# A change to a kernel

A Trainium2 kernel in Tile. Each change is traced through the code before it is run; then its result is given, and at the end why.

## The inputs

From the reference program:

~~~python
D_MODEL = 1024
BATCH = 1
SEQ = 512
DEPTH = 1
CHUNK = 64
EPS = 1e-6
NEG_INF = -1e30
ATT_HEADS = 8
ATT_HEAD_DIM = 64
ATT_WIDTH = ATT_HEADS * ATT_HEAD_DIM
LEFT_CHUNKS = 8
BAND_CHUNKS = LEFT_CHUNKS + 1
BAND = BAND_CHUNKS * CHUNK
REL_MAX = 128
REL_BUCKETS = (CHUNK - 1) + REL_MAX + 1
SSM_WIDTH = D_MODEL - ATT_WIDTH
SSM_GROUP = 16
SSM_GROUPS = SSM_WIDTH // SSM_GROUP
SSM_STATE = 64
MIX_WIDTH = ATT_WIDTH + SSM_WIDTH
IN_WIDTH = 3 * ATT_WIDTH + SSM_WIDTH
MEM_LEN = 256
MEM_HEADS = 4
MEM_HEAD_DIM = D_MODEL // MEM_HEADS
PEER_HEADS = 8
PEER_KEYS = 128
PEER_EXPERTS = PEER_KEYS * PEER_KEYS
PEER_TOPK = 16
PEER_QDIM = 256
PEER_BLOCK = 128
DEPTH_2 = 2
SSD_HEAD_DIM = 64
SSD_INNER = D_MODEL
SSD_HEADS = SSD_INNER // SSD_HEAD_DIM
SSD_GROUPS = 2
SSD_STATE = 128
SSD_CONV = 4
SSD_CHUNK = 128
SSD_XBC = SSD_INNER + 2 * SSD_GROUPS * SSD_STATE
MLA_HEADS = D_MODEL // 128
MLA_NOPE = 128
MLA_ROPE = 64
MLA_V = 128
MLA_Q_LORA = D_MODEL // 2
MLA_QBLOCK = 128
def setup_inputs(seed=0):
    out = dict(first_inputs(seed))
    for name, value in second_inputs(seed + 1).items():
        if name != "x":
            out[name + "_2"] = value
    return out
def setup_inputs(seed=0):
    import zlib
    import numpy as np
    out = dict(_drawn_inputs(seed))
    spreads = {}
    factors = {'att_q_g': 2.762,
     'ssm_lam_re': 33.251,
     'ssm_b_glu': 6.856,
     'norm_mem_g': 8.0,
     'norm_memkv_g': 7.022,
     'mem_q_g': 8.0,
     'mem_k_g': 8.0,
     'norm1_g_2': 3.117,
     'ssd_conv_b_2': 8.0,
     'ssd_d_2': 64.0,
     'ssd_norm_g_2': 23.997,
     'mla_q_norm_g_2': 8.0,
     'mla_kv_norm_g_2': 8.0,
     'gdn_norm_g_2': 8.0,
     'norm2_g_2': 2.867,
     'final_norm_g_2': 7.945}
    for name, (base, spread) in spreads.items():
        noise = np.random.default_rng([zlib.crc32(name.encode()), seed]).standard_normal(out[name].shape)
        drawn = base * np.exp(spread * noise) if base else spread * noise
        out[name] = jnp.asarray(drawn.astype(out[name].dtype))
    for name, factor in factors.items():
        out[name] = (out[name] * factor).astype(out[name].dtype)
    return out
~~~

## The kernel

This version passes the check below. Parts that the changes do not touch are left out, as marked.

~~~python
import math
from itertools import chain, islice
from contextlib import ExitStack, nullcontext
import numpy as np
import concourse.bacc as bacc
import concourse.bass as bass
import concourse.tile as tile
from concourse import mybir
from concourse.bass_utils import run_bass_kernel_spmd
F32 = mybir.dt.float32
F32R = mybir.dt.float32r
I32 = mybir.dt.int32
U32 = mybir.dt.uint32
AF = mybir.ActivationFunctionType
OP = mybir.AluOpType
AX = mybir.AxisListType
PSUM = bass.MemoryType.PSUM
DRAM = bass.MemoryType.DRAM
NEG = -1e30
P = 128
T = 512
EPS = 1e-6
def f32(ap):
    return ap.bitcast(F32)
def interleave(gens, width):
    gens, live = iter(gens), []
    while True:
        if len(live) < width:
            live += [g for g in [next(gens, None)] if g is not None]
        if not live:
            return
        live = [g for g in live if next(g, live) is not live]
        yield
def lockstep(gens, width):
    for _ in interleave(gens, width):
        pass
class Builder:
    def __init__(self, tc, d, ctx):
        self.tc, self.nc, self.d = tc, tc.nc, d
        self.n = 0
        self.home = {}
        self.rush = False
        self.turn, self.three = 0, True
        self.sb = ctx.enter_context(tc.tile_pool(name="sb", bufs=1))
        self.pp = ctx.enter_context(tc.tile_pool(name="pp", bufs=1, space=PSUM))
        self.dr = ctx.enter_context(tc.tile_pool(name="dr", bufs=1, space=DRAM))
        self.consts()
    def t(self, shape, dt=F32, tag=None, bufs=1, pool=None):
        self.n += 1
        name = f"{tag or 'u'}_{self.n}"
        pool = pool or self.home.get(tag) or self.sb
        return pool.tile(list(shape), dt, name=name, tag=tag or name, bufs=bufs)
    def w2(self, dt=F32):
        return self.t([P, T], dt, "w2", 8)
    def wg(self, dt=F32):
        return self.t([P, T], dt, "wg", 6)
    def small(self, shape, dt=F32):
        n = int(np.prod(shape[1:]))
        size, bufs = next(x for x in ((16, 38), (64, 8), (128, 5)) if n <= x[0])
        full = self.t([P, size], dt, f"sm{size}", bufs)
        ap = full[: shape[0], :n]
        if len(shape) == 3:
            ap = ap.rearrange("p (a b) -> p a b", b=shape[2])
        return ap
    def psg(self):
        self.turn = (self.turn + 1) % 3
        if self.turn == 0 and self.three:
            return self.t([P, T], F32, "o", 1, self.pp)
        return self.t([P, T], F32, "g", 2, self.pp)
    def pss(self):
        return self.t([P, T], F32, "s", 5, self.pp)
# ... lines 72 to 89 left out
    def rsqrt(self, out, x, scale, eps):
        nc, shape = self.nc, list(x.shape)
        v = self.small(shape)
        nc.vector.tensor_scalar(v, x, float(scale), float(eps), op0=OP.mult, op1=OP.add)
        sh = self.small(shape, I32)
        nc.vector.tensor_scalar(sh, v.bitcast(I32), 1, None, op0=OP.logical_shift_right)
        y = self.small(shape)
        nc.vector.tensor_scalar(y.bitcast(I32), sh, -1, 0x5F3759DF, op0=OP.mult, op1=OP.add)
        for i in range(3):
            a = self.small(shape)
            nc.vector.tensor_tensor(a, y, y, op=OP.mult)
            b = self.small(shape)
            nc.vector.scalar_tensor_tensor(b, a, -0.5, v, op0=OP.mult, op1=OP.mult)
            y2 = out if i == 2 else self.small(shape)
            nc.vector.scalar_tensor_tensor(y2, b, 1.5, y, op0=OP.add, op1=OP.mult)
            y = y2
    def split(self, src, H, L):
        nc = self.nc
        nc.scalar.activation(H, src, AF.Copy)
        nc.vector.tensor_tensor(L, src, f32(H), op=OP.subtract)
    def hl(self, tag, bufs=8, n=T, pool=None):
        return tuple(self.t([P, T], F32R, tag + k, bufs, pool)[:, :n] for k in "HL")
    def weight(self, ap, kc, tag="w", bufs=2, pool=None):
        nc = self.nc
        r = self.t([P, 8, P], F32, "wr", 3)[:, :kc]
        nc.sync.dma_start(r, ap)
        H, L = (self.t([P, 8, P], F32R, tag + k, bufs, pool)[:, :kc] for k in "HL")
        with self.tc.high_priority() if self.rush else nullcontext():
            self.split(r, H, L)
        return H, L
    def mm3(self, ps, wH, wL, xs, start=True, stop=True):
        nc = self.nc
        n = len(xs)
        for k, (xH, xL) in enumerate(xs):
            s, e = start and k == 0, stop and k == n - 1
            nc.tensor.matmul(ps, wH[:, k], xH, start=s, stop=False)
            nc.tensor.matmul(ps, wH[:, k], xL, start=False, stop=False)
            nc.tensor.matmul(ps, wL[:, k], xH, start=False, stop=e)
    def gemm(self, ap, xs, n=T, ps=None):
        H, L = ap if isinstance(ap, tuple) else self.weight(ap, len(xs))
        ps = self.psg()[:, :n] if ps is None else ps
        self.mm3(ps, H, L, xs)
        return ps
    def colsum(self, ps, acc, n=T):
        for tb in range(n // P):
            self.nc.tensor.matmul(ps[:, tb:tb + 1], acc[:, tb * P:(tb + 1) * P],
                                  self.ones[:, :1], start=True, stop=True)
    def rowbc(self, ps, col, n=T):
        nb = n // P
        self.nc.tensor.transpose(ps[:nb, :P], col, self.ident)
        x = self.parts[0]
        self.parts.reverse()
        self.split2(ps[:nb, :P], x)
        for tb in range(nb):
            self.nc.tensor.matmul(ps[:, tb * P:(tb + 1) * P], self.eye[:, tb:tb + 1].to_broadcast([P, P]), x, start=True, stop=True)
    def split2(self, src, x):
        n = src.shape[0]
        self.split(src, x[:n], x[32:32 + n])
    def sumsq(self, srcs, n=T, w2=None):
        nc = self.nc
        acc = self.t([P, T], F32, "acc", 1)[:, :n]
        for i, s in enumerate(srcs):
            if i == 0:
                nc.scalar.activation(acc, s, AF.Square)
            else:
                q = (w2 or self.w2)()[:, :n]
                nc.scalar.activation(q, s, AF.Square)
                nc.vector.tensor_tensor(acc, acc, q, op=OP.add)
        return acc
    def rstd_rows(self, srcs, width, eps=EPS, n=T, w2=None, pss=None):
        pss = pss or self.pss
        acc = self.sumsq(srcs, n, w2)
        cs = pss()
        self.colsum(cs, acc, n)
        r = self.small([P, n // P])
        self.rsqrt(r, cs[:, :n // P], 1.0 / width, eps)
        ps = pss()[:, :n]
        self.rowbc(ps, r, n)
        return ps
    def rstd_tile(self, srcs, width, eps=EPS, out=None):
        acc = self.sumsq(srcs)
        cs, ps = self.pss(), self.pss()
        self.colsum(cs, acc)
        r = self.small([P, T // P])
        self.rsqrt(r, cs[:, :T // P], 1.0 / width, eps)
        self.rowbc(ps, r)
        out = acc if out is None else out
        self.nc.scalar.copy(out, ps)
        return out
    def gain_split(self, srcs, gains, tiles):
        nc, out = self.nc, []
        for s, g in zip(srcs, gains):
            H, L = tiles()
            nc.scalar.activation(H, s, AF.Copy, scale=g)
            nc.vector.scalar_tensor_tensor(L, s, g, f32(H), op0=OP.mult, op1=OP.subtract)
            out.append((H, L))
        return out
    def norm_split(self, srcs, gains, width, tag, eps=EPS, n=T, bufs=8, pool=None, w2=None, pss=None, rs=None):
        nc = self.nc
        ps = self.rstd_rows(srcs, width, eps, n, w2, pss) if rs is None else rs
        out = []
        for s, g in zip(srcs, gains):
            v = (w2 or self.w2)()[:, :n]
            nc.vector.scalar_tensor_tensor(v, s, g, ps, op0=OP.mult, op1=OP.mult)
            H, L = self.hl(tag, bufs, n, pool)
            self.split(v, H, L)
            out.append((H, L))
        return out
    def transpose4(self, ps, src, n=T):
        for tb in range(n // P):
            self.nc.tensor.transpose(ps[:, tb * P:(tb + 1) * P], src[:, tb * P:(tb + 1) * P],
                                     self.ident)
    def causal_probs(self, score, masks, scale, pTs):
        nc = self.nc
        n = [(i + 1) * P for i in range(4)]
        order = (3, 0, 2, 1)
        R2 = range(2)
        def blocks(tile):
            made = [{} for _ in R2]
            def at(h, i):
                t = {3: 0, 0: 1, 2: 1, 1: 2}[i]
                if t not in made[h]:
                    made[h][t] = tile()
                x = made[h][t]
                return {3: x, 0: x[:, :P], 2: x[:, P:], 1: x[:, :2 * P]}[i]
            return at
        ps, s, pt = blocks(self.pss), blocks(self.w2), blocks(self.pss)
# ... lines 217 to 235 left out
        for h in R2:
            for i in order:
                self.transpose4(pt(h, i), s(h, i), n[i])
                for k in range(i + 1):
                    nc.scalar.copy(pTs[h][k][:, (i - k) * P:(i - k + 1) * P], pt(h, i)[:, k * P:(k + 1) * P])
            yield
    def prob_tiles(self, pool, bufs):
        t = self.t([P, 10 * P], F32, "pT", bufs, pool)
        return [t[:, o * P:(o + 4 - k) * P] for k, o in enumerate((0, 4, 7, 9))]
def fm(w):
    K, N = w.shape
    return w.reshape(K // 128, 128, N // 128, 128).transpose(2, 1, 0, 3)
def cols(v):
    return v.reshape(-1, 128).T
def layout(x):
    f = lambda n: np.asarray(x[n])
    g = lambda n: np.asarray(x[n])[0]
    o = {}
    o["xT"] = f("x")[0].T.reshape(8, 128, 512)
    o["w_in"] = fm(g("w_in"))
    o["vec1"] = np.concatenate(
        [cols(g("norm_mix_g")), np.tile(g("att_q_g"), 2)[:, None], np.tile(g("att_k_g"), 2)[:, None],
# ... lines 258 to 261 left out
    o["bias"] = g("rel_bias")[:, np.clip(p + 384 - m, -63, 128) + 63]
    a = lambda n: g(n).reshape(16, 2, 64).transpose(1, 2, 0).reshape(128, 16)
    o["s5v"] = np.concatenate(
        [a("ssm_lam_re"), a("ssm_lam_im"),
         np.repeat(g("ssm_log_step").reshape(16, 2).T, 64, 0)], 1)
    b = lambda v: v.reshape(16, 2, 64, 16).transpose(1, 2, 0, 3).reshape(128, 256)
    o["s5m"] = np.concatenate(
        [b(g("ssm_b_re")), b(g("ssm_b_im")), b(g("ssm_c_re").transpose(0, 2, 1)),
         b(g("ssm_c_im").transpose(0, 2, 1))], 1)
    o["s5d"] = np.broadcast_to(g("ssm_d")[None], (16, 32, 16))
    o["w_glu"] = fm(g("ssm_w_glu"))
    o["w_out"] = fm(g("w_out"))
    o["memT"] = f("mem")[0].T.reshape(8, 128, 256)
    for n in "qkvo":
        o["w_mem_" + n] = fm(g("w_mem_" + n))
    o["w_pq"] = fm(g("w_peer_q"))
    o["keys"] = g("peer_keys").reshape(16, 128, 128).transpose(2, 0, 1)
    o["pu"] = g("peer_u").reshape(128, 128, 8, 128).transpose(0, 3, 2, 1)
    o["pv"] = g("peer_v").reshape(128, 128, 1024)
    o["pos"] = f("positions_2")
    inv = np.float32(10000.0) ** (-np.arange(0, 64, 2, dtype=np.float32) / np.float32(64))
    o["inv"] = np.tile(inv.astype(np.float32), 4)[:, None]
    w = f("w_in_2")
    parts = [fm(l) for l in w[:, :, 0:2560]]
    parts2 = [fm(l) for l in w[:, :, 2576:3344]]
    misc = [fm(np.concatenate([l[:, 3344:3408], l[:, 2560:2576], l[:, 6480:6496],
                               np.zeros((1024, 32), l.dtype)], 1)) for l in w]
    parts3 = [fm(l) for l in w[:, :, 3408:6480]]
    gates = [fm(l) for l in w[:, :, 6496:9568]]
    o["w_in2"] = np.stack([np.concatenate(z, 0) for z in zip(parts, parts2, misc, parts3, gates)])
    uq = f("mla_w_uq_2").reshape(2, 512, 8, 192)
    uq = np.concatenate([uq[..., :128].reshape(2, 512, 1024), uq[..., 128:].reshape(2, 512, 512)], 2)
    o["w_uq2"] = np.stack([fm(l) for l in uq])
    ukv = f("mla_w_ukv_2").reshape(2, 256, 8, 2, 128).transpose(0, 1, 3, 2, 4).reshape(2, 256, 2048)
    o["w_ukv2"] = np.stack([fm(l) for l in ukv])
    o["w_o2"] = np.stack([np.stack([fm(l) for l in f(n)], 0) for n in
                          ("w_ssd_out_2", "w_mla_out_2", "w_gdn_out_2", "w_out_2")], 1)
    o["w_up2"] = np.stack([fm(l) for l in f("w_up_2")])
    o["w_dn2"] = np.stack([np.stack([fm(l[i * 1024:(i + 1) * 1024]) for i in range(4)])
                           for l in f("w_down_2")])
    v2 = []
    for l in range(2):
        h = lambda n: f(n)[l]
        v2.append(np.concatenate(
# ... lines 306 to 308 left out
            + [cols(c) for c in h("ssd_conv_w_2")] + [cols(c) for c in h("gdn_conv_w_2")], 1))
    o["vec2"] = np.stack(v2)
    o["row2"] = np.stack([np.broadcast_to(np.concatenate(
        [f("ssd_dt_bias_2")[l], f("gdn_dt_bias_2")[l], f("ssd_a_log_2")[l], f("gdn_a_log_2")[l]])[None],
        (128, 48)) for l in range(2)])
    o["fin"] = cols(f("final_norm_g_2"))
    return {k: np.ascontiguousarray(v) for k, v in o.items()}
V_MIX, V_QG, V_KG, V_AO, V_SO, V_BG, V_NM, V_NKV, V_MQ, V_MK, V_NP = 0, 8, 9, 10, 14, 18, 22, 30, 38, 40, 42
def exp_precise(B, out, x):
    nc, s = B.nc, list(x.shape)
    v = B.small(s)
    nc.vector.tensor_scalar(v, x, -87.0, 88.0, op0=OP.max, op1=OP.min)
# ... lines 321 to 340 left out
def pieces(x, bits, n):
    out = []
    for _ in range(n - 1):
        e = math.floor(math.log2(abs(x)))
        q = 2.0 ** (e - bits + 1)
        c = math.floor(x / q) * q
        out.append(c)
        x -= c
    return out + [x]
TWO_PI = pieces(2 * math.pi, 7, 4)
def reduce_angle(B, x, tmp):
    nc = B.nc
    n = tmp()
    nc.vector.tensor_scalar(n, x, 1.0 / (2 * math.pi), 12582912.0, op0=OP.mult, op1=OP.add)
    nc.vector.tensor_scalar(n, n, -12582912.0, None, op0=OP.add)
    r = x
    for c in TWO_PI:
        r2 = tmp()
        nc.vector.scalar_tensor_tensor(r2, n, -c, r, op0=OP.mult, op1=OP.add)
        r = r2
    return r
PI_F = float(np.nextafter(np.float32(math.pi), np.float32(0)))
def sin_cos(B, x, tmp):
# ... lines 364 to 375 left out
    return s, c
def cmul(B, or_, oi, ar, ai, br, bi, t, neg_i=False):
    v = B.nc.vector
    x, y = t(), t()
# ... lines 380 to 389 left out
class S5:
    def __init__(self, B, pool):
        self.B, self.pool = B, pool
# ... lines 393 to 439 left out
    def matrices(self, q):
        B, nc, pool = self.B, self.B.nc, self.pool
        t = lambda shape, tag, bufs=1: B.t(shape, F32, tag, bufs, pool)
        G = slice(4 * q, 4 * q + 4)
# ... lines 444 to 448 left out
        dec, er, ei = t([P, 4, 64], "dec", 2), t([P, 4, 64], "rotr", 2), t([P, 4, 64], "roti", 2)
# ... lines 450 to 489 left out
        pss = [B.pss() for _ in range(2)]
# ... lines 491 to 507 left out
    def run(self, u, mats, outer):
        B, nc, pool = self.B, self.B.nc, self.pool
        t = lambda shape, tag, bufs=1: B.t(shape, F32, tag, bufs, pool)
        dec, er, ei, car, cai, inj, toep = mats
        ud = B.t([8, 16, 8, 64], F32, "ud", 2, B.dr)
        nc.sync.dma_start(ud.rearrange("g c s j -> (g c) (s j)"), u)
        U = t([P, 8, 64], "U", 1)
# ... lines 515 to 518 left out
        ps = B.pss().rearrange("p (k g j) -> p k g j", k=2, g=4)
# ... lines 520 to 525 left out
        wr, wi = t([P, 4, 64], "w", 2), t([P, 4, 64], "w", 2)
# ... lines 527 to 543 left out
        pss = [B.pss() for _ in range(2)]
# ... lines 545 to 562 left out
def glu(B, yt, xs, vec):
    nc = B.nc
    hb = B.small([P, 4])
    nc.vector.tensor_scalar(hb, vec[:, V_BG:V_BG + 4], 0.5, None, op0=OP.mult)
    for n in range(4):
        ps = B.gemm(B.d["w_glu"][n], xs)
        th = B.w2()
        nc.scalar.activation(th, ps, AF.Tanh, bias=hb[:, n:n + 1], scale=0.5)
        nc.vector.scalar_tensor_tensor(yt[n], th, 1.0, yt[n], op0=OP.add, op1=OP.mult)
def glu_norm(B, yt, vec):
    ps = B.rstd_rows(yt, 512, 4 * EPS)
    out = []
    for n in range(4):
        v = B.w2()
        B.nc.vector.scalar_tensor_tensor(v.rearrange("p (j s) -> p s j", s=8),
                                         yt[n].rearrange("p (s j) -> p s j", s=8),
                                         vec[:, V_SO + n:V_SO + n + 1],
                                         ps.rearrange("p (s j) -> p s j", s=8), op0=OP.mult, op1=OP.mult)
        H, L = B.hl("x")
        B.split(v, H, L)
        out.append((H, L))
    return out
def attention_pair(B, qT, kT, vt, j, out, pool):
    nc = B.nc
    R2 = range(2)
    biases = []
    for h in R2:
        bias = B.t([P, T], F32, "bias", 2, pool)
        nc.sync.dma_start(bias, B.d["bias"][2 * j + h])
        nc.vector.memset(bias[0:64, 448:512], NEG)
        biases.append(bias)
    pTs = [B.prob_tiles(pool, 2) for _ in R2]
    yield
    def score(pss, i):
        for h in R2:
            lo = 64 * h
            nc.tensor.matmul(pss[h], qT[lo:lo + 64, i * P:(i + 1) * P], kT[lo:lo + 64, :(i + 1) * P],
                             start=True, stop=True)
    yield from B.causal_probs(score, biases, 1.0, pTs)
    for k in range(4):
        for h in R2:
            lo = 64 * h
            n = 64 * (2 * j + h)
            nc.tensor.matmul(out[lo:lo + 64, k * P:], vt[:, k, n:n + 64], pTs[h][k], start=k == 0, stop=k == 3)
def mixers(B, vec, memory, new_h):
    nc, tc = B.nc, B.tc
    w = B.d["w_in"]
    with tc.tile_pool(name="mixers", bufs=1) as pool:
        hm = B.t([P, 2], F32, "hm", 1, pool)
        nc.vector.memset(hm, 0.0)
        nc.vector.memset(hm[0:64, 0:1], 1.0)
        nc.vector.memset(hm[64:128, 1:2], 1.0)
        sel = B.t([P, 2, P], F32R, "sel", 1, pool)
        nc.vector.tensor_copy(sel.rearrange("p a (b d) -> p (a b) d", d=64),
                              f32(B.eye)[:, 0:4].unsqueeze(2).to_broadcast([P, 4, 64]))
        xq = [B.t([P, T], F32, "qk", 8, pool) for _ in range(8)]
        for k in range(8):
            nc.sync.dma_start(xq[k], B.d["xT"][k])
        xs = B.gain_split(xq, [vec[:, V_MIX + k:V_MIX + k + 1] for k in range(8)], lambda: B.hl("x"))
        rs = B.rstd_tile(xq, 1024, out=B.t([P, T], F32, "rs", 1, pool))
        yt, kv, att, pairs = [], [], [], []
        def ssm(p5):
            s5 = S5(B, p5)
            us = []
            for n in range(4):
                ps = B.gemm(w[12 + n], xs)
                u = B.t([P, T], F32, "u4", 5, pool)
                nc.vector.tensor_tensor(u.rearrange("p (s j) -> p s j", s=8), ps.rearrange("p (j s) -> p s j", s=8),
                                        rs.rearrange("p (j s) -> p s j", s=8), op=OP.mult)
                us.append(u)
            yield
            mats = []
            def prepare():
                for n in range(4):
                    while len(yt) < n - 1:
                        yield
                    mats.append((yield from s5.matrices(n)))
            def run():
                for n in range(4):
                    while len(mats) <= n:
                        yield
                    yt.append((yield from s5.run(us[n], mats[n], pool)))
            yield from interleave([prepare(), run()], 2)
        qg = B.t([P, 1], F32, "qg", 1, pool)
        nc.vector.tensor_scalar(qg, vec[:, V_QG:V_QG + 1], 0.125, None, op0=OP.mult)
        vt = B.t([P, 4, T], F32, "vt", 1, pool)
        def attend():
            for n in range(4):
                ps = B.gemm(w[8 + n], xs)
                v = B.w2()
                nc.vector.tensor_tensor(v, ps, rs, op=OP.mult)
                pt = B.pss()
                B.transpose4(pt, v)
                nc.vector.tensor_copy(vt[:, :, n * P:(n + 1) * P], pt.rearrange("p (b f) -> p b f", b=4))
                yield
            B.rush = False
            yield from interleave([chain(*(pair(j) for j in range(4)), memories()), heads()], 2)
        def pair(j):
# ... lines 661 to 677 left out
            rt = B.pss()
            for tb in range(4):
                nc.tensor.transpose(rt[:4, tb * P:(tb + 1) * P], r[:, 4 * tb:4 * tb + 4], B.ident)
            rT = B.w2(F32R)
            nc.gpsimd.memset(f32(rT), 0.0)
            B.split2(rt[:4], rT)
            for i in range(2):
                ps = B.pss()
                nc.tensor.matmul(ps, sel[:, i], rT, start=True, stop=True)
                nc.vector.scalar_tensor_tensor(raw[i], raw[i], vec[:, V_KG:V_KG + 1] if i else qg, ps,
                                               op0=OP.mult, op1=OP.mult)
            pairs.append(raw)
            yield
        def heads():
            for j in range(4):
                while len(pairs) <= j:
                    yield
                ps = B.t([P, T], F32, "o", 1, B.pp)
                yield from attention_pair(B, *pairs[j], vt, j, ps, pool)
                att.append(B.t([P, T], F32, "qk", 8, pool))
                nc.scalar.copy(att[-1], ps)
        def memories():
            g = memory()
            while not kv:
                for _ in range(2):
                    try:
                        next(g)
                    except StopIteration as end:
                        kv.append(end.value)
                        return
                yield
        B.rush = True
        B.three = False
        with tc.tile_pool(name="s5", bufs=1) as p5:
            lockstep([attend(), ssm(p5)], 2)
        B.three = True
        ys = []
        for y in yt:
            H, L = B.hl("x")
            B.split(y, H, L)
            ys.append((H, L))
        a = B.norm_split(att, [vec[:, V_AO + n:V_AO + n + 1] for n in range(4)], 512, "x")
        glu(B, yt, ys, vec)
        with tc.tile_pool(name="wo", bufs=1) as wo:
            begun = []
            for n in range(3):
                H, L = B.weight(B.d["w_out"][n], 8, "wo", 3, wo)
                ps = B.psg()
                B.mm3(ps, H, L, a, stop=False)
                begun.append((ps, H[:, 4:], L[:, 4:]))
            s = glu_norm(B, yt, vec)
            for ps, H, L in begun:
                B.mm3(ps, H, L, s, start=False)
    h, hpool = new_h()
    for n in range(8):
        nc.sync.dma_start(h[n], B.d["xT"][n])
        ps = begun[n][0] if n < len(begun) else B.gemm(B.d["w_out"][n], a + s)
        nc.vector.tensor_tensor(h[n], h[n], ps, op=OP.add)
    return h, hpool, kv[0]
def vcol(vec, base, n):
    return [vec[:, base + k:base + k + 1] for k in range(n)]
def head_norms(B, raw, gains, per, width, n=T, w2=None, pss=None):
    nc = B.nc
    heads, nb = len(raw) // per, n // P
    pss = pss or B.pss
    cs = pss()
    for h in range(heads):
        acc = B.sumsq(raw[h * per:(h + 1) * per], n, w2)
        B.colsum(cs[:, h * nb:(h + 1) * nb], acc, n)
    r = B.small([P, heads * nb])
    B.rsqrt(r, cs[:, :heads * nb], 1.0 / width, EPS)
    for h in range(heads):
        ps = pss()[:, :n]
        B.rowbc(ps, r[:, h * nb:(h + 1) * nb], n)
        for k in range(per):
            s = raw[h * per + k]
            nc.vector.scalar_tensor_tensor(s, s, gains[k], ps, op0=OP.mult, op1=OP.mult)
def head_norm(B, raw, gains, width):
    acc = B.sumsq(raw)
    cs = B.pss()
    B.colsum(cs, acc)
    r = B.small([P, T // P])
    B.rsqrt(r, cs[:, :T // P], 1.0 / width, EPS)
    yield
    ps = B.pss()
    B.rowbc(ps, r)
    for s, g in zip(raw, gains):
        B.nc.vector.scalar_tensor_tensor(s, s, g, ps, op0=OP.mult, op1=OP.mult)
    yield
def memory_kv(B, vec, pool):
    nc, M = B.nc, 256
    mem = []
    own = dict(w2=lambda: B.t([P, M], F32, "wm", 2, pool), pss=B.psg)
    for k in range(8):
        m = B.t([P, M], F32, "mk", 8, pool)
        nc.sync.dma_start(m, B.d["memT"][k])
        mem.append(m)
    ms = B.norm_split(mem, vcol(vec, V_NKV, 8), 1024, "x", n=M, **own)
    kT = []
    yield
    for n in range(8):
        ps = B.gemm(B.d["w_mem_k"][n], ms, M)
        k = B.t([P, M], F32, "mk", 8, pool)
        nc.scalar.copy(k, ps)
        kT.append(k)
        yield
    head_norms(B, kT, vcol(vec, V_MK, 2), 2, M, M, **own)
    yield
    v = B.t([P, 2, 1024], F32, "mv", 1, pool)
    for n in range(8):
        ps = B.gemm(B.d["w_mem_v"][n], ms, M)
        f = own["w2"]()
        nc.scalar.copy(f, ps)
        yield
        pt = B.psg()
        B.transpose4(pt, f, M)
        nc.vector.tensor_copy(v[:, :, n * P:(n + 1) * P], pt[:, :M].rearrange("p (b f) -> p b f", b=2))
        yield
    return kT, v
def memory_head(B, query, kT, v, gains, out, hd, pool):
    nc, M, R4 = B.nc, 256, range(4)
    qT = []
    for k in range(2):
        qT.append(query(2 * hd + k))
        yield
    yield from head_norm(B, qT, gains, M)
    pT = [B.t([P, T], F32, "mpT", 4, pool) for _ in range(2)]
    ps, p = [], []
    for i in R4:
        if i % 2 == 0:
            t = B.pss()
        ps.append(t[:, M * (i % 2):M * (i % 2) + M])
        for k in range(2):
            nc.tensor.matmul(ps[i], qT[k][:, i * P:(i + 1) * P], kT[2 * hd + k],
                             start=k == 0, stop=k == 1)
    yield
    nmx, sm, ri = (B.small([P, 4]) for _ in range(3))
    for i in R4:
        c = slice(i, i + 1)
        nc.vector.tensor_reduce(nmx[:, c], ps[i], axis=AX.X, op=OP.max, negate=True)
        if i % 2 == 0:
            t = B.w2()
        p.append(t[:, M * (i % 2):M * (i % 2) + M])
        nc.scalar.activation(p[i], ps[i], AF.Exp, bias=nmx[:, c], accum_out=sm[:, c])
        nc.vector.reciprocal(ri[:, c], sm[:, c])
        nc.vector.tensor_scalar(p[i], p[i], ri[:, c], None, op0=OP.mult)
    yield
    for k in range(2):
        pt = B.pss()
        for i in R4:
            nc.tensor.transpose(pt[:, i * P:(i + 1) * P], p[i][:, k * P:(k + 1) * P], B.ident)
        nc.scalar.copy(pT[k], pt)
    yield
    for c in range(2):
        n = 2 * hd + c
        ps = B.pss()
        for k in range(2):
            nc.tensor.matmul(ps, v[:, k, n * P:(n + 1) * P], pT[k], start=k == 0, stop=k == 1)
        H, L = B.hl("x")
        B.split(ps, H, L)
        out[n] = (H, L)
def memory_attention(B, h, kv, vec, pool):
    nc, M = B.nc, 256
    kT, v = kv
    xs = B.gain_split(h, vcol(vec, V_NM, 8), lambda: B.hl("x"))
    rs = B.rstd_tile(h, 1024, out=B.t([P, T], F32, "mrs", 1, pool))
    def query(n):
        ps = B.gemm(B.d["w_mem_q"][n], xs)
        q = B.t([P, T], F32, "mq", 8, pool)
        nc.vector.tensor_tensor(q, ps, rs, op=OP.mult)
        return q
    g = B.small([P, 2])
    nc.vector.tensor_scalar(g, vec[:, V_MQ:V_MQ + 2], 1.0 / 16, None, op0=OP.mult)
    out = [None] * 8
    lockstep((memory_head(B, query, kT, v, vcol(g, 0, 2), out, hd, pool) for hd in range(4)), 2)
    for n in range(8):
        ps = B.gemm(B.d["w_mem_o"][n], out)
        nc.vector.tensor_tensor(h[n], h[n], ps, op=OP.add)
FILL = (6, 4, 2, 2)
LOW = -3.0e38
AHEAD = sum(FILL) + 32
def top16(B, vals, idx, src, tmp):
    v = B.nc.vector
    v.max(vals[:, 0:8], src)
    v.max_index(idx[:, 0:8], vals[:, 0:8], src)
    v.match_replace(tmp, vals[:, 0:8], src, LOW)
    v.max(vals[:, 8:16], tmp)
    v.max_index(idx[:, 8:16], vals[:, 8:16], tmp)
def route(B, h, gains, xs, gd, pool, pool2, filler):
    nc = B.nc
    t = lambda shape, tag, bufs=1, dt=F32: B.t(shape, dt, tag, bufs, pool)
    keys = t([P, 16, P], "keys")
    nc.sync.dma_start(keys, B.d["keys"])
# ... lines 871 to 887 left out
        ps = B.pss()
        for tb in range(4):
# ... lines 890 to 893 left out
        for tb in range(4):
# ... lines 895 to 898 left out
    for tb in range(4):
# ... lines 900 to 944 left out
        ps = B.pss()
# ... lines 946 to 950 left out
        for hb in range(4):
            G = t([P, P, 32], "G", 2)
# ... lines 953 to 968 left out
def activate(B, xs, i, pool):
    a = B.t([P, T], F32, "ga", 4, pool)
    B.nc.scalar.activation(a, B.gemm(B.d["pu"][i], xs), AF.Gelu)
    return a
def experts(B, xs, h, gd, ahead, aside, pool, pool2, n1=128):
# ... lines 974 to 976 left out
    def operands(i):
# ... lines 978 to 992 left out
        W = (t([P, T], "WH", 6, F32R), t([P, T], "WL", 6, F32R))
# ... lines 994 to 996 left out
        V = (t([P, 8, P], "VH", 5, F32R), t([P, 8, P], "VL", 5, F32R))
# ... lines 998 to 1013 left out
def peer(B, h, vec, aside):
# ... lines 1015 to 1019 left out
    with tc.tile_pool(name="peer", bufs=1) as pool:
        B.home = {"sm128": pool}
        B.rush = True
        xs = []
        def filler(n):
            for _ in range(n):
                i, a = next(todo), ad[len(ahead)]
                B.nc.sync.dma_start(a, activate(B, xs, i, pool))
                ahead[i] = a
        with tc.tile_pool(name="route", bufs=1) as p2:
            route(B, h, vcol(vec, V_NP, 8), xs, gd, p2, pool, filler)
        with tc.tile_pool(name="experts", bufs=1) as p2:
            experts(B, xs, h, gd, ahead, aside(), pool, p2)
        B.rush = False
N1, CB, SN, QN, KN, GN, N2, DS, CW, GW = 0, 8, 20, 28, 32, 34, 35, 43, 51, 99
Z, XBC, CQ, CKV, MISC, QKV, GZ, GATE = 0, 8, 20, 24, 26, 27, 43, 51
class Second:
    def __init__(self, B):
        self.B = B
    def setup(self, pool):
        B, nc, v = self.B, self.B.nc, self.B.nc.vector
# ... lines 1041 to 1077 left out
class Layer:
    def __init__(self, B, S, l, pool):
        self.B, self.S, self.l, self.pool = B, S, l, pool
# ... lines 1081 to 1091 left out
    def dram(self, tag, n):
        return self.B.t([n, P, T], F32, tag, 2, self.B.dr)
# ... lines 1094 to 1106 left out
    def ssd_conv(self, xs, c, out, rs=None):
        B = self.B
        w = [self.cv[:, 12 * k + c:12 * k + c + 1] for k in range(4)]
        ps = B.gemm(self.w[XBC + c], xs)
        if rs is not None:
            x = B.wg()
            with B.tc.high_priority():
                B.nc.vector.tensor_tensor(x, ps, rs, op=OP.mult)
            ps = x
        self.conv(ps, w, self.cv[:, 112 + c:113 + c], out)
    def gdn_conv(self, xs, c, out):
        w = [self.cv[:, 48 + 16 * k + c:48 + 16 * k + c + 1] for k in range(4)]
        self.conv(self.B.gemm(self.w[QKV + c], xs), w, None, out)
    def silu2(self, xs, c):
        B, nc = self.B, self.B.nc
        ps = B.gemm(self.w[c], xs)
        th, z = B.wg(), B.wg()
        nc.scalar.activation(th, ps, AF.Tanh, scale=0.5)
        nc.vector.scalar_tensor_tensor(z, th, 1.0, ps, op0=OP.add, op1=OP.mult)
        return z
    def gate(self, xs, b, n):
        B = self.B
        ps = B.gemm(self.w[GATE + 8 * b + n], xs)
        th = B.wg()
        B.nc.scalar.activation(th, ps, AF.Tanh, scale=0.5)
        return th
    def gates(self, xs, dst):
        for n in range(8):
            self.B.nc.sync.dma_start(dst[n], self.gate(xs, 2, n))
            yield
    def decays(self, xs, rs):
        B, nc, pool = self.B, self.B.nc, self.pool
# ... lines 1139 to 1141 left out
        ps = B.gemm(self.w[MISC], xs)
# ... lines 1143 to 1148 left out
        pt = B.pss()
        for tb in range(4):
# ... lines 1151 to 1181 left out
        ps = B.pss()
# ... lines 1183 to 1190 left out
        pt = B.pss()
        for tb in range(4):
# ... lines 1193 to 1204 left out
    def rows(self, j):
        B = self.B
        ps = B.pss()
        B.nc.tensor.matmul(ps, B.eye[:, j:j + 1].to_broadcast([P, P]), self.cumT, start=True, stop=True)
        return ps
    def ssd(self, xs, xr, rs, decays, px, pool):
        B, nc = self.B, self.B.nc
# ... lines 1212 to 1214 left out
        for g in range(2):
# ... lines 1216 to 1262 left out
            for k in range(4):
                py = B.pss()
                e1s, e2s = [], []
                for e in range(2):
                    j = 8 * g + 2 * k + e
                    R = self.rows(j)
# ... lines 1269 to 1290 left out
    def ssd_end(self, xs, ys, out):
        for g, x in enumerate(ys):
            for k in range(4):
                self.B.nc.vector.tensor_tensor(x[k], x[k], self.silu2(xs, Z + 4 * g + k), op=OP.mult)
                yield
            out += self.B.norm_split(x, vcol(self.vec, SN + 4 * g, 4), 512, "y", 4 * EPS)
    def rope(self, out, x):
        B, nc, S = self.B, self.B.nc, self.S
        H, L = B.w2(F32R), B.w2(F32R)
        B.split(x, H, L)
        pr = B.pss()
        for k, y in enumerate((H, L)):
            nc.tensor.matmul(pr, S.rot, y, start=k == 0, stop=k == 1)
        a = B.w2()
        nc.vector.tensor_tensor(a, x, S.cos, op=OP.mult)
        b = B.w2()
        nc.vector.tensor_tensor(b, pr, S.sin, op=OP.mult)
        nc.vector.tensor_tensor(out, a, b, op=OP.add)
    def mla(self, xs, gates, pool):
        B, nc, S = self.B, self.B.nc, self.S
        v = nc.vector
        t = lambda shape, tag, bufs=1: B.t(shape, F32, tag, bufs, pool)
        def latent(c0, n):
            if n == 4:
                two = [t([P, 10 * P], "pT", 2) for _ in range(2)]
                raw = [two[c // 2][:, T * (c % 2):T * (c % 2) + T] for c in range(n)]
            else:
                raw = [t([P, T], tag, 3) for tag in ("qn", "kn")]
            for c in range(n):
                nc.scalar.copy(raw[c], B.gemm(self.w[c0 + c], xs))
            return raw
        def normed(raw, gains, tag):
            n = len(raw)
            return B.norm_split(raw, vcol(self.vec, gains, n), P * n, tag, bufs=n, pool=pool)
        cq = normed(latent(CQ, 4), QN, "cq")
        ckv = normed(latent(CKV, 2), KN, "ckv")
        for _ in gates:
            pass
        kpe, kr = t([P, T], "kpe"), B.w2()
        for lo in (0, 64):
            nc.sync.dma_start(kr[lo:lo + 64], self.kd)
        self.rope(kpe, kr)
        scale = 192.0 ** -0.5
        out = []
        R2 = range(2)
        for j in range(4):
            qpe = t([P, T], "qpe", 2)
            self.rope(qpe, B.gemm(B.d["w_uq2"][self.l, 8 + j], cq))
            qn, kn, vt = [], [], []
            for h in (2 * j, 2 * j + 1):
                qn.append(t([P, T], "qn", 3))
                kn.append(t([P, T], "kn", 3))
                nc.scalar.copy(qn[-1], B.gemm(B.d["w_uq2"][self.l, h], cq))
                nc.scalar.copy(kn[-1], B.gemm(B.d["w_ukv2"][self.l, h], ckv))
                f = B.w2()
                nc.scalar.copy(f, B.gemm(B.d["w_ukv2"][self.l, 8 + h], ckv))
                ps = B.pss()
                B.transpose4(ps, f)
                vt.append(t([P, T], "vt", 3))
                v.tensor_copy(vt[-1], ps)
            pTs = [B.prob_tiles(pool, 2) for _ in R2]
            def score(pss, i):
                sl, n = slice(i * P, (i + 1) * P), (i + 1) * P
                for h in R2:
                    nc.tensor.matmul(pss[h], qn[h][:, sl], kn[h][:, :n], start=True, stop=False)
                for h in R2:
                    lo = 64 * h
                    nc.tensor.matmul(pss[h], qpe[lo:lo + 64, sl], kpe[lo:lo + 64, :n], start=False, stop=True)
            for _ in B.causal_probs(score, [S.cmask] * 2, scale, pTs):
                pass
            for h in R2:
                ps = B.pss()
                for k in range(4):
                    nc.tensor.matmul(ps[:, k * P:], vt[h][:, k * P:(k + 1) * P], pTs[h][k],
                                     start=k == 0, stop=k == 3)
                H, L = B.hl("y")
                B.split(ps, H, L)
                out.append((H, L))
        return out
    def gdn_convs(self, xs, dst):
        self.conved = 0
        for c in (x for j in range(4) for x in (j, 4 + j, 8 + 2 * j, 9 + 2 * j)):
            o = self.B.wg()
            self.gdn_conv(xs, c, o)
            self.B.nc.sync.dma_start(dst[c], o)
            self.conved += 1
            yield
    def gdn_prep(self, cd, pool):
        B, nc = self.B, self.B.nc
        v = nc.vector
        D = self.D = {n: self.dram(n, k) for n, k in (("ktd", 4), ("vbd", 8), ("atd", 8), ("qgd", 8))}
        D["ad"] = B.t([8, 4, P * P + P], F32, "gad", 2, B.dr)
        D["td"] = B.t([2, 8, 4, P, 32], F32, "td", 2, B.dr)
        A = B.t([P, 32, 32], F32, "blkA", 1, pool)
        yield from interleave((self.gdn_prep_pair(cd, A, pool, j) for j in range(4)), 2)
# ... lines 1386 to 1394 left out
        v.tensor_copy(tt, ti.rearrange("p l m -> p m l"))
        for k, x in enumerate((ti, tt)):
            nc.sync.dma_start(D["td"][k].rearrange("h c (a l) m -> (h c a) (l m)", a=4),
                              x.rearrange("p l m -> p (l m)"))
    def gdn_prep_pair(self, cd, A, pool, j):
        B, nc, S, D = self.B, self.B.nc, self.S, self.D
# ... lines 1401 to 1403 left out
        sl = [slice(c * P, (c + 1) * P) for c in range(4)]
# ... lines 1405 to 1425 left out
        pk, pq, ps = B.pss(), B.pss(), B.pss()
# ... lines 1427 to 1431 left out
        v.tensor_tensor(blk(qk), blk(pq), bc(B.tri), op=OP.mult)
        B.transpose4(ps, k)
        kt = t("out", 3)
# ... lines 1435 to 1437 left out
        for hv in (2 * j, 2 * j + 1):
# ... lines 1439 to 1441 left out
            R = self.rows(n)
# ... lines 1443 to 1472 left out
    def gdn(self, dst, pool):
        lockstep((self.gdn_head(self.D, dst, pool, hv) for hv in range(8)), 2)
    def gdn_head(self, D, dst, pool, hv):
        B, nc, S = self.B, self.B.nc, self.S
# ... lines 1477 to 1479 left out
        sl = [slice(c * P, (c + 1) * P) for c in range(4)]
# ... lines 1481 to 1483 left out
        a, at, qg, vb, kt = (t(x) for x in ("a", "at", "qg", "vb", "kt"))
# ... lines 1485 to 1501 left out
        py = B.pss()
# ... lines 1503 to 1517 left out
        py = B.pss()
# ... lines 1519 to 1571 left out
        pt = B.pss()
        B.transpose4(pt, o)
        o2 = B.w2()
        nc.scalar.activation(o2, pt, AF.Copy, scale=self.hg)
        nc.sync.dma_start(dst[hv], o2)
    def gdn_end(self, xs, src):
        B, nc = self.B, self.B.nc
        out = []
        for n in range(8):
            o, y = B.wg(), B.wg()
            nc.sync.dma_start(o, src[n])
            nc.vector.tensor_tensor(y, o, self.silu2(xs, GZ + n), op=OP.mult)
            H, L = B.hl("y")
            B.split(y, H, L)
            out.append((H, L))
        return out
    def out_proj(self, b, ys, dst):
        B = self.B
        for n in range(8):
            ps = B.gemm(B.d["w_o2"][self.l, b, n], ys)
            o = B.wg()
            B.nc.scalar.copy(o, ps)
            B.nc.sync.dma_start(dst[n], o)
    def run(self, h, hpool, new_h):
        B, nc, tc = self.B, self.B.nc, self.B.tc
# ... lines 1597 to 1600 left out
        xs = B.norm_split(h, g, 1024, "x", rs=rs)
# ... lines 1602 to 1607 left out
        B.rush = True
# ... lines 1609 to 1611 left out
        with tc.tile_pool(name=f"ssdx{self.l}", bufs=1) as px:
            with tc.tile_pool(name=f"ssd{self.l}", bufs=1) as pool:
                ys = self.ssd(xs, xr, rs, decays, px, pool)
            with tc.tile_pool(name=f"prep{self.l}", bufs=1) as pool:
# ... lines 1616 to 1623 left out
        with tc.tile_pool(name=f"mla{self.l}", bufs=1) as pool:
            self.out_proj(1, self.mla(xs, gates, pool), od[1])
        with tc.tile_pool(name=f"gdn{self.l}", bufs=1) as pool:
# ... lines 1627 to 1641 left out
        for n in range(8):
# ... lines 1643 to 1649 left out
            H, L = B.hl("x")
# ... lines 1651 to 1658 left out
    def ffn(self, h):
        B, nc = self.B, self.B.nc
        xs = B.gain_split(h, vcol(self.vec, N2, 8), lambda: B.hl("x"))
        rs = B.rstd_tile(h, 1024)
        for g in range(4):
            fs = []
            for c in range(8):
# ... lines 1666 to 1669 left out
                H, L = B.hl("y")
# ... lines 1671 to 1675 left out
def final(B, h, out):
    nc = B.nc
    g = B.t([P, 8], F32, "fin")
    nc.sync.dma_start(g, B.d["fin"])
    ps = B.rstd_rows(h, 1024)
    for k in range(8):
        o = B.w2()
        nc.vector.scalar_tensor_tensor(o, h[k], g[:, k:k + 1], ps, op0=OP.mult, op1=OP.mult)
        nc.sync.dma_start(out[k], o)
def program(tc, d, out):
    nc = tc.nc
    with ExitStack() as ctx:
        B = Builder(tc, d, ctx)
        vec = B.t([P, 50], F32, "vec1")
        nc.sync.dma_start(vec, d["vec1"])
        def new_h():
            pool = ExitStack()
            p = pool.enter_context(tc.tile_pool(name="h", bufs=1))
            return [B.t([P, T], F32, f"h{k}", 1, p) for k in range(8)], pool
        with ExitStack() as side:
            def memory():
                pool = side.enter_context(tc.tile_pool(name="memory", bufs=1, side="right"))
                return memory_kv(B, vec, pool)
            h, hpool, kv = mixers(B, vec, memory, new_h)
            with tc.tile_pool(name="memory2", bufs=1) as pool:
                memory_attention(B, h, kv, vec, pool)
        S = Second(B)
        peer(B, h, vec, lambda: S.setup(ctx.enter_context(tc.tile_pool(name="tables", bufs=1, side="right"))))
        pool = ctx.enter_context(tc.tile_pool(name="second", bufs=1, side="right"))
        B.home = {k: pool for k in ("yH", "yL", "wg", "sm128")}
# ... lines 1706 to 1709 left out
def kernel(**inputs):
    arrays = layout(inputs)
    nc = bacc.Bacc("TRN2", target_bir_lowering=False, num_devices=1)
    d = {n: nc.dram_tensor(f"in_{n}", a.shape, mybir.dt.from_np(a.dtype), kind="ExternalInput").ap()
         for n, a in arrays.items()}
    out = nc.dram_tensor("out_0", (8, P, T), F32, kind="ExternalOutput").ap()
    with tile.TileContext(nc) as tc:
        program(tc, d, out)
    r = run_bass_kernel_spmd(nc, [{f"in_{n}": a for n, a in arrays.items()}], core_ids=[0])
    return np.ascontiguousarray(r.results[0]["out_0"].reshape(1024, T).T)[None]
~~~

## The check

Each version is built for the chip and then run in the instruction-level simulator with its race detector on. The run must end, and the outputs must be finite and agree with the reference within bounds. A version can fail by a data race, a semaphore race, a deadlock, NaN or inf, wrong values, a read of memory that it has not written, or a refusal by the build. The simulator fills memory that was never written with NaN and refuses most reads of bytes that still belong to an earlier tile. Tile gives a tile its slot at its first write; tiles of one tag take their slots in the order in which the code first writes them, while other ready work may be reordered; a deadlock over slots is found when the kernel is built.

## Change 1, to the kernel above

~~~diff
--- before.py
+++ after.py
@@ -125,6 +125,14 @@
             nc.tensor.matmul(ps, wH[:, k], xH, start=s, stop=False)
             nc.tensor.matmul(ps, wH[:, k], xL, start=False, stop=False)
             nc.tensor.matmul(ps, wL[:, k], xH, start=False, stop=e)
+    def mm3_rows(self, ps, wH, wL, xs, tb, start=True, stop=True):
+        nc = self.nc
+        n, sl = len(xs), slice(tb * P, (tb + 1) * P)
+        for k, (xH, xL) in enumerate(xs):
+            s, e = start and k == 0, stop and k == n - 1
+            nc.tensor.matmul(ps, xH[:, sl], wH[:, k], start=s, stop=False)
+            nc.tensor.matmul(ps, xH[:, sl], wL[:, k], start=False, stop=False)
+            nc.tensor.matmul(ps, xL[:, sl], wH[:, k], start=False, stop=e)
     def gemm(self, ap, xs, n=T, ps=None):
         H, L = ap if isinstance(ap, tuple) else self.weight(ap, len(xs))
         ps = self.psg()[:, :n] if ps is None else ps
@@ -272,8 +280,9 @@
     o["w_glu"] = fm(g("ssm_w_glu"))
     o["w_out"] = fm(g("w_out"))
     o["memT"] = f("mem")[0].T.reshape(8, 128, 256)
-    for n in "qkvo":
+    for n in "qko":
         o["w_mem_" + n] = fm(g("w_mem_" + n))
+    o["w_mem_v"] = g("w_mem_v").reshape(4, 2, 128, 2, 512).transpose(3, 0, 2, 1, 4)
     o["w_pq"] = fm(g("w_peer_q"))
     o["keys"] = g("peer_keys").reshape(16, 128, 128).transpose(2, 0, 1)
     o["pu"] = g("peer_u").reshape(128, 128, 8, 128).transpose(0, 3, 2, 1)
@@ -293,7 +302,8 @@
     uq = np.concatenate([uq[..., :128].reshape(2, 512, 1024), uq[..., 128:].reshape(2, 512, 512)], 2)
     o["w_uq2"] = np.stack([fm(l) for l in uq])
     ukv = f("mla_w_ukv_2").reshape(2, 256, 8, 2, 128).transpose(0, 1, 3, 2, 4).reshape(2, 256, 2048)
-    o["w_ukv2"] = np.stack([fm(l) for l in ukv])
+    o["w_uk2"] = np.stack([fm(l[:, :1024]) for l in ukv])
+    o["w_uv2"] = ukv[:, :, 1024:].reshape(2, 2, 128, 4, 256).transpose(0, 3, 2, 1, 4)
     o["w_o2"] = np.stack([np.stack([fm(l) for l in f(n)], 0) for n in
                           ("w_ssd_out_2", "w_mla_out_2", "w_gdn_out_2", "w_out_2")], 1)
     o["w_up2"] = np.stack([fm(l) for l in f("w_up_2")])
@@ -616,8 +626,12 @@
         nc.vector.tensor_copy(sel.rearrange("p a (b d) -> p (a b) d", d=64),
                               f32(B.eye)[:, 0:4].unsqueeze(2).to_broadcast([P, 4, 64]))
         xq = [B.t([P, T], F32, "qk", 8, pool) for _ in range(8)]
+        B.rush = True
+        begin = []
         for k in range(8):
             nc.sync.dma_start(xq[k], B.d["xT"][k])
+            if k in (1, 3):
+                begin.append(B.weight(w[12][:, 4 * (k // 2):4 * (k // 2) + 4], 4))
         xs = B.gain_split(xq, [vec[:, V_MIX + k:V_MIX + k + 1] for k in range(8)], lambda: B.hl("x"))
         rs = B.rstd_tile(xq, 1024, out=B.t([P, T], F32, "rs", 1, pool))
         yt, kv, att, pairs = [], [], [], []
@@ -625,7 +639,12 @@
             s5 = S5(B, p5)
             us = []
             for n in range(4):
-                ps = B.gemm(w[12 + n], xs)
+                if n == 0:
+                    ps = B.psg()
+                    for i, (H, L) in enumerate(begin):
+                        B.mm3(ps, H, L, xs[4 * i:4 * i + 4], start=i == 0, stop=i == 1)
+                else:
+                    ps = B.gemm(w[12 + n], xs)
                 u = B.t([P, T], F32, "u4", 5, pool)
                 nc.vector.tensor_tensor(u.rearrange("p (s j) -> p s j", s=8), ps.rearrange("p (j s) -> p s j", s=8),
                                         rs.rearrange("p (j s) -> p s j", s=8), op=OP.mult)
@@ -706,7 +725,6 @@
                         kv.append(end.value)
                         return
                 yield
-        B.rush = True
         B.three = False
         with tc.tile_pool(name="s5", bufs=1) as p5:
             lockstep([attend(), ssm(p5)], 2)
@@ -720,9 +738,9 @@
         glu(B, yt, ys, vec)
         with tc.tile_pool(name="wo", bufs=1) as wo:
             begun = []
-            for n in range(3):
-                H, L = B.weight(B.d["w_out"][n], 8, "wo", 3, wo)
-                ps = B.psg()
+            for n in range(5):
+                H, L = B.weight(B.d["w_out"][n], 8, "wb", 5, wo)
+                ps = B.psg() if n < 3 else B.pss()
                 B.mm3(ps, H, L, a, stop=False)
                 begun.append((ps, H[:, 4:], L[:, 4:]))
             s = glu_norm(B, yt, vec)
@@ -784,16 +802,21 @@
     head_norms(B, kT, vcol(vec, V_MK, 2), 2, M, M, **own)
     yield
     v = B.t([P, 2, 1024], F32, "mv", 1, pool)
-    for n in range(8):
-        ps = B.gemm(B.d["w_mem_v"][n], ms, M)
-        f = own["w2"]()
-        nc.scalar.copy(f, ps)
-        yield
-        pt = B.psg()
-        B.transpose4(pt, f, M)
-        nc.vector.tensor_copy(v[:, :, n * P:(n + 1) * P], pt[:, :M].rearrange("p (b f) -> p b f", b=2))
+    for i in range(2):
+        ps = [B.psg() for _ in range(2)]
+        for j in range(4):
+            w = wide(B, B.d["w_mem_v"][i, j])
+            for tb in range(2):
+                B.mm3_rows(ps[tb], *w, ms[2 * j:2 * j + 2], tb, start=j == 0, stop=j == 3)
+        for tb in range(2):
+            nc.scalar.copy(v[:, tb, i * T:(i + 1) * T], ps[tb])
         yield
     return kT, v
+def wide(B, ap):
+    k, n = ap.shape[1:]
+    r = lambda x: x.rearrange("p a b -> p (a b)").rearrange("p (k n) -> p k n", k=k)
+    return [r(x) for x in B.weight(ap.rearrange("p k n -> p (k n)").rearrange("p (a b) -> p a b", b=P),
+                                   k * n // P)]
 def memory_head(B, query, kT, v, gains, out, hd, pool):
     nc, M, R4 = B.nc, 256, range(4)
     qT = []
@@ -840,9 +863,10 @@
     nc, M = B.nc, 256
     kT, v = kv
     xs = B.gain_split(h, vcol(vec, V_NM, 8), lambda: B.hl("x"))
+    begun = {n: B.gemm(B.d["w_mem_q"][n], xs) for n in (0, 2)}
     rs = B.rstd_tile(h, 1024, out=B.t([P, T], F32, "mrs", 1, pool))
     def query(n):
-        ps = B.gemm(B.d["w_mem_q"][n], xs)
+        ps = begun.pop(n) if n in begun else B.gemm(B.d["w_mem_q"][n], xs)
         q = B.t([P, T], F32, "mq", 8, pool)
         nc.vector.tensor_tensor(q, ps, rs, op=OP.mult)
         return q
@@ -1336,18 +1360,20 @@
         for j in range(4):
             qpe = t([P, T], "qpe", 2)
             self.rope(qpe, B.gemm(B.d["w_uq2"][self.l, 8 + j], cq))
-            qn, kn, vt = [], [], []
+            qn, kn = [], []
+            vt = B.t([P, 2, 4, P], F32, "vt", 2, pool)
+            w = wide(B, B.d["w_uv2"][self.l, j])
+            for i in range(2):
+                ps = B.psg()
+                for tb in range(2):
+                    B.mm3_rows(ps[:, 256 * tb:256 * tb + 256], *w, ckv, 2 * i + tb)
+                nc.scalar.copy(vt[:, :, 2 * i:2 * i + 2].rearrange("p e b d -> p b e d"),
+                               ps.rearrange("p (b e d) -> p b e d", b=2, e=2))
             for h in (2 * j, 2 * j + 1):
                 qn.append(t([P, T], "qn", 3))
                 kn.append(t([P, T], "kn", 3))
                 nc.scalar.copy(qn[-1], B.gemm(B.d["w_uq2"][self.l, h], cq))
-                nc.scalar.copy(kn[-1], B.gemm(B.d["w_ukv2"][self.l, h], ckv))
-                f = B.w2()
-                nc.scalar.copy(f, B.gemm(B.d["w_ukv2"][self.l, 8 + h], ckv))
-                ps = B.pss()
-                B.transpose4(ps, f)
-                vt.append(t([P, T], "vt", 3))
-                v.tensor_copy(vt[-1], ps)
+                nc.scalar.copy(kn[-1], B.gemm(B.d["w_uk2"][self.l, h], ckv))
             pTs = [B.prob_tiles(pool, 2) for _ in R2]
             def score(pss, i):
                 sl, n = slice(i * P, (i + 1) * P), (i + 1) * P
@@ -1361,7 +1387,7 @@
             for h in R2:
                 ps = B.pss()
                 for k in range(4):
-                    nc.tensor.matmul(ps[:, k * P:], vt[h][:, k * P:(k + 1) * P], pTs[h][k],
+                    nc.tensor.matmul(ps[:, k * P:], vt[:, h, k], pTs[h][k],
                                      start=k == 0, stop=k == 3)
                 H, L = B.hl("y")
                 B.split(ps, H, L)
~~~

### Trace

1. The hunks in order.
 - `mm3_rows` is new: stationary `xH[:, sl]`, moving `wH[:, k]`, output token rows.
 - `layout`: `w_mem_v` becomes (2,4,128,2,512). `w_ukv2` becomes `w_uk2` and `w_uv2`, the latter (2,4,128,2,256).
 - `mixers`: `B.rush = True` moves up. Two `B.weight(w[12][:, ...], 4)` calls fill `begin` (tags `wr`, `wH`, `wL`), and `ssm` consumes it at n == 0.
 - `w_out`: five begun groups under tag `wb` with 5 bufs. PSUM comes from `psg` three times and `pss` twice.
 - `memory_kv`: v comes straight in token rows, with two `psg` tiles per half. `wide` is new.
 - `memory_attention`: two query gemms start before `rstd_tile`.
 - `mla`: `vt` is [P,2,4,P], 2 bufs, fed by `mm3_rows`. The final matmul reads `vt[:, h, k]`.

2. Is the operand order of `mm3_rows` right? The Trainium skill's TensorE page gives `lhsT.T @ rhs`. `xH[:, sl]` is [128 features, 128 tokens] and `wH[:, k]` is [128 features, n], so the result is [128 tokens, n]. The three products HH, HL and LH match `mm3`. The start flag falls on the first product and the stop flag on the last. Closed.

3. Does `w_mem_v` index properly? Rows of 1024 split as (j 4, kk 2, p 128) and columns as (i 2, 512). `transpose(3,0,2,1,4)` gives [i, j, p, kk, n]. `wide` sees k=2, n=512, flattens to 1024 and views it as 8 x 128, so kc=8. The returned view is [128,2,512]. For j=0 it uses `ms[0:2]`, for j=3 `ms[6:8]`, which are feature chunks 2j and 2j+1. Output is 512 fp32, one bank. `v[:, tb, i * T:(i + 1) * T]` receives tokens of block tb and columns 512i onwards, as before. The two groups (tb 0 and 1) interleave in two different PSUM tiles, so neither start clears the other's bits. Both are `g` tiles, there are two slots, and no third `psg` is asked for before their copies. Closed.

4. Does `w_uv2` index properly? The v half is reshaped (l, kk, p, j, 256) and transposed to (l, j, p, kk, 256). `wide` gets k=2, n=256, kc=4 and a contiguous prefix of each partition's row. Columns are (e, d) for heads 2j+e. For i=1, tb=1 the token block is 3 and the output is `ps[:, 256:512]`. The second group's start clears the bank's bits only after the first group has finished, and the data stays. The copy maps (b,e,d) into `vt[:, e, 2i+b, d]`, with three free dimensions on each side. The later read `vt[:, h, k]` is [128 tokens, 128 d]. All four blocks are written by i=0 and i=1. The K side reads `w_uk2[l, h]`, the first 1024 columns. Closed.

5. Do the five begun `w_out` groups run out of banks? Three consecutive `psg` calls with `three` true take g, g, o in some rotation. Two `s` tiles are held out of five. `glu_norm` calls `rstd_rows`, which takes two more `s` tiles, making four. `glu` comes earlier and its tiles are read before. From n=5 the gemms ask `psg` after the additions of n=0..2 were written. `wb` holds 5 of 5. Growth is 4 tiles of 4096 bytes, 16 KiB, in the `wo` pool after `s5` closed; the full total cannot be formed from the printed lines.

6. Do the begun queries wedge `psg`? Two tiles are held, and `rstd_tile` uses only `pss`. Head 0 pops n=0, then gemms n=1 on the third bank. Head 1 pops n=2 on the same round, before its own n=3 gemm. Every holder's reader is written before the tile that needs its slot. Closed.

7. What does `begin` hold? `self.weight(..., tag="w", bufs=2)` gives `wH` and `wL` two slots each. At k=1 it writes `wH` #1 with chunks 0:4, at k=3 `wH` #2 with chunks 4:8. The slices are correct. Both slots of both tags are now full, and the only readers are the matmuls in `ssm` at n == 0, `B.mm3(ps, H, L, xs[4 * i:4 * i + 4], ...)`. `gain_split` and `rstd_tile` take no `w` tile.

8. Is another `w` tile asked for before those matmuls? The generators start through `lockstep([attend(), ssm(p5)], 2)`. `interleave` adds one generator per round. Round 1: live = [attend], which runs to its first yield, inside `for n in range(4)`. That writes `B.gemm(w[8], xs)`: `wH` #3, `wL` #3, and PSUM `g` #1, since `B.three = False` sends every `psg` to tag `g`. Round 2: attend again, with `wH` #4 and `g` #2. Only then does ssm start, with `g` #3 written by the begun matmuls.

9. Can reordering save it? `wH` #3 needs the slot of #1, released only after the begun matmuls. Those first write `g` #3. Tiles of one tag are first written in code order, so `g` #3 follows `g` #1 and `g` #2. `g` #1 is first written by the matmul that reads `wH` #3. The cycle is: split into `wH` #3 -> release of `wH` #1 -> begun matmuls -> `g` #3 -> `g` #1 -> `wH` #3.

10. Does anything break the cycle? Could `g` #1 get its first write from another instruction? `mm3` starts with `wH[:, k]`, so no. Could the earlier `B.rush = True` help? High priority changes only the rank of ready work, and the split is not ready without a slot. `B.home` is empty here, so tag `w` lives in `sb` with the same two slots. The third `wr` slot lets the load of w[8] land, but not its split. S5's hidden lines are reached only in round 2 and cannot release the begun weights without these matmuls. The cycle stands on every schedule.

11. Weighing: the index changes, PSUM groups and bank counts of the other hunks close. The held `begin` weights with `attend` first in line form a certain slot cycle, met while the kernel is being built and before any number is computed. The hidden space totals are only a secondary doubt. The forecast is a deadlock over slots of `wH`/`wL` and `g`.

Verdict before the run: it deadlocks (chance of passing: 5 in 100).

### Result

The version deadlocked.

~~~text
DeadlockException: Deadlock detected!
Tile kt_315_1035 (needed by I-1036, InstMemset from kernel.py::509) is waiting for a slot of tag 'kt' of pool 's5' (bufs=1); all of that tag's slots are held by kt_305_1006.
Tile rotr_482_1664 (needed by I-1668, InstMemset from kernel.py::462) is waiting for a slot of tag 'rotr' of pool 's5' (bufs=2); all of that tag's slots are held by rotr_222_724, rotr_341_1115.
Tile roti_483_1665 (needed by I-1669, InstMemset from kernel.py::463) is waiting for a slot of tag 'roti' of pool 's5' (bufs=2); all of that tag's slots are held by roti_223_725, roti_342_1116.
Tile x_549_1841 (needed by I-1843, InstMemset from kernel.py::547) is waiting for a slot of tag 'x' of pool 's5' (bufs=2); all of that tag's slots are held by x_399_1305, x_400_1306.
Tile wH_66_216 (needed by I-218, InstActivation from kernel.py::108) is waiting for a slot of tag 'wH' of pool 'sb' (bufs=2); all of that tag's slots are held by wH_19_98, wH_22_106.
Tile wr_204_616 (needed by I-617, InstDMACopy from kernel.py::115) is waiting for a slot of tag 'wr' of pool 'sb' (bufs=3); all of that tag's slots are held by wr_199_583, wr_65_214, wr_71_253.
Tile dq_445_1510 (needed by I-1511, InstDMACopy from kernel.py::496) is waiting for a slot of tag 'dq' of pool 's5' (bufs=1); all of that tag's slots are held by dq_301_984.
Tile bias_475_1642 (needed by I-1643, InstDMACopy from kernel.py::601) is waiting for a slot of tag 'bias' of pool 'mixers' (bufs=2); all of that tag's slots are held by bias_311_1025, bias_312_1028.
Tile dec_481_1663 (needed by I-1666, InstTensorCopy from kernel.py::460) is waiting for a slot of tag 'dec' of pool 's5' (bufs=2); all of that tag's slots are held by dec_221_723, dec_340_1114.
Tile s5m_480_1661 (needed by I-1662, InstDMACopy from kernel.py::456) is waiting for a slot of tag 's5m' of pool 's5' (bufs=1); all of that tag's slots are held by s5m_339_1112.
[cut]
~~~

## Trying a fix

Steps 7 to 9 found this fault: `wH_66_216` is the `wH` #3 of step 9, and `wH_19_98` and `wH_22_106` are the two `begin` tiles. The repair must write the begun matmuls before `attend` starts, into a bank outside tag `g`. The message is cut.

~~~diff
--- before.py
+++ after.py
@@ -634,4 +634,7 @@
                 begin.append(B.weight(w[12][:, 4 * (k // 2):4 * (k // 2) + 4], 4))
         xs = B.gain_split(xq, [vec[:, V_MIX + k:V_MIX + k + 1] for k in range(8)], lambda: B.hl("x"))
+        first = B.t([P, T], F32, "o", 1, B.pp)
+        for i, (H, L) in enumerate(begin):
+            B.mm3(first, H, L, xs[4 * i:4 * i + 4], start=i == 0, stop=i == 1)
         rs = B.rstd_tile(xq, 1024, out=B.t([P, T], F32, "rs", 1, pool))
         yt, kv, att, pairs = [], [], [], []
@@ -640,10 +643,5 @@
             us = []
             for n in range(4):
-                if n == 0:
-                    ps = B.psg()
-                    for i, (H, L) in enumerate(begin):
-                        B.mm3(ps, H, L, xs[4 * i:4 * i + 4], start=i == 0, stop=i == 1)
-                else:
-                    ps = B.gemm(w[12 + n], xs)
+                ps = first if n == 0 else B.gemm(w[12 + n], xs)
                 u = B.t([P, T], F32, "u4", 5, pool)
                 nc.vector.tensor_tensor(u.rearrange("p (s j) -> p s j", s=8), ps.rearrange("p (j s) -> p s j", s=8),
~~~

The begun matmuls now need only `begin`, `xs` and the `o` bank, so both `w` slots can come free without the split of `w[8]`. `ssm` reads `first` in round 2, long before `heads` asks for `o`, and both `g` slots stay with the gemms. `psg` is called once less, but any three turns still give g, g, o. The remaining doubt is space: five `wb` pairs take 40 KiB, and `vt` in `mla` grows by 2 KiB beside hidden tiles. A pass is likelier than not. Chance of passing: 75 in 100.

The patched version passed the check.

The run confirms that the begun matmuls, written before `lockstep` and into the `o` bank, remove the deadlock; the patched version was not run on a chip. It cures the fault and keeps the early loads and the other hunks, with the `ssm` hunk rewritten; its price is that `o` stays held until `ssm` reads `first`. A separate tag for the two `begin` weights would also break the cycle of step 9, untested, so "must" in the try is too strict. The patch moves the matmuls and changes their bank at once, and the run does not tell which of the two was needed. The space doubt did not come true, but no hunk was tested alone.

## Why change 1 failed

The rule that decides the case is the stated Tile one: tiles of one tag are first written in code order. It ties the begun matmuls, as writers of the third `g` tile, behind two gemms that need the weight slots those matmuls hold. The printed part of the message shows the held weight slots but no `g` tile; that link is read from the code.

Before the change, `ssm` took its weights inside `B.gemm(w[12 + n], xs)`, in the same call as the matmuls that release them. In the printed lines, `ssm` held no unread `w` tile while another generator was traced.

On a chip. The build stops while the instructions are being ordered, so no program exists and nothing reaches a chip.

The trace in hindsight. The forecast of the trace was right, and by the real cause. Steps 8 and 9 decided it. Step 7 is false in "the only readers are the matmuls in `ssm` at n == 0": `split` also reads each `wH` tile, through `f32(H)` in its subtraction. Those reads need nothing from the held slots, so the cycle is unchanged. The patched version keeps the `w_out`, `memory_kv`, query and `mla` hunks, so its run settles the open space total of step 5 and agrees with the closings of steps 3 to 6, though it tests them only together.

To carry over. When a change loads weights early and fills every slot of a shared tag, check that the matmuls which free them do not depend on a later tile of that tag. The dependence can run through the order of first writes in the PSUM tag those matmuls write, so follow that tag together with the generators' starting order.
